# Expert output scratch: clearing the overflow rows of `y_d`, and the matching store counts in the scalar, sync and pool programs

A Trainium2 kernel in raw Bass, reviewed for correctness before it was run.

## The reference

~~~python
import math
import jax
import jax.numpy as jnp
from jax import lax
import numpy as np
D_MODEL = 1024
BATCH = 1
SEQ = 512
DEPTH = 1
DEC_BATCH = 1
DEC_SEQ = 256
PAST_LEN = 128
A_HEADS = 4
A_HD = 64
A_VD = 2 * A_HD
A_ROT = A_HD // 4
A_THETA = 500000.0
Q_BLOCK = 128
R_HEADS = 4
R_DK = 64
R_DV = 2 * R_DK
R_CHUNK = 128
R_THETA = 10000.0
N_GROUPS = 4
EXPERTS_PER_GROUP = 8
N_EXPERTS = N_GROUPS * EXPERTS_PER_GROUP
TOP_K = 2
D_EXPERT = 512
EXPERT_BLOCK = 256
EPS = 1e-6
A_QK_W = A_HEADS * 2 * A_HD
A_V_W = A_HEADS * A_VD
R_QK_W = R_HEADS * R_DK
R_V_W = R_HEADS * R_DV
IN_WIDTHS = (A_QK_W, A_QK_W, A_V_W, R_QK_W, R_QK_W, R_V_W, R_V_W, D_MODEL, D_MODEL)
D_IN = sum(IN_WIDTHS)
kernel_name = 'hybrid_diffattn_retention_hmoe'
def rmsnorm(x, g=None):
    xf = x.astype(jnp.float32)
    y = xf * lax.rsqrt(jnp.mean(xf * xf, axis=-1, keepdims=True) + EPS)
    if g is not None:
        y = y * g.astype(jnp.float32)
    return y.astype(x.dtype)
def partial_rotary(x, pos, rot_dim, theta):
    inv = theta ** (-jnp.arange(0, rot_dim, 2, dtype=jnp.float32) / rot_dim)
    ang = pos[:, None] * inv[None, :]
    cos = jnp.cos(ang)
    sin = jnp.sin(ang)
    xf = x.astype(jnp.float32)
    half = rot_dim // 2
    x1 = xf[..., :half]
    x2 = xf[..., half:rot_dim]
    out = jnp.concatenate([x1 * cos - x2 * sin, x2 * cos + x1 * sin, xf[..., rot_dim:]], axis=-1)
    return out.astype(x.dtype)
def diff_attention(q, k, v, lam, subln_g, lam_init):
    B, S = q.shape[0], q.shape[1]
    pos = jnp.arange(S, dtype=jnp.float32)
    q = partial_rotary(jnp.transpose(q, (0, 2, 3, 1, 4)), pos, A_ROT, A_THETA)
    k = partial_rotary(jnp.transpose(k, (0, 2, 3, 1, 4)), pos, A_ROT, A_THETA)
    v = jnp.transpose(v, (0, 2, 1, 3))
    nb = S // Q_BLOCK
    qb = jnp.moveaxis(q.reshape(B, A_HEADS, 2, nb, Q_BLOCK, A_HD), 3, 0)
    scale = A_HD ** -0.5
    def one_block(qblk):
        s = jnp.einsum('bhcqd,bhckd->bhcqk', qblk, k, preferred_element_type=jnp.float32) * scale
        p = jax.nn.softmax(s, axis=-1)
        a = p[:, :, 0] - lam * p[:, :, 1]
        return jnp.einsum('bhqk,bhkv->bhqv', a.astype(v.dtype), v)
    o = lax.map(one_block, qb)
    o = jnp.transpose(o, (1, 0, 3, 2, 4)).reshape(B, S, A_HEADS, A_VD)
    o = rmsnorm(o, subln_g) * (1.0 - lam_init)
    return o.reshape(B, S, A_V_W)
def _decay_scan(u, decay, reverse):
    def step(state, u_i):
        return decay * state + u_i, state
    _, states = lax.scan(step, jnp.zeros_like(u[:, :, 0]), jnp.moveaxis(u, 2, 0), reverse=reverse)
    return jnp.moveaxis(states, 0, 2)
def retention(q, k, v, decay_f, decay_b):
    B, S = q.shape[0], q.shape[1]
    C = R_CHUNK
    n = S // C
    f32 = jnp.float32
    pos = jnp.arange(S, dtype=f32)
    qf = partial_rotary(jnp.transpose(q, (0, 2, 1, 3)).astype(f32), pos, R_DK, R_THETA)
    kf = partial_rotary(jnp.transpose(k, (0, 2, 1, 3)).astype(f32), pos, R_DK, R_THETA) * (R_DK ** -0.5)
    vf = jnp.transpose(v, (0, 2, 1, 3)).astype(f32)
    qc = qf.reshape(B, R_HEADS, n, C, R_DK)
    kc = kf.reshape(B, R_HEADS, n, C, R_DK)
    vc = vf.reshape(B, R_HEADS, n, C, R_DV)
    lgf = -jnp.exp(decay_f.astype(f32))[:, None]
    lgb = -jnp.exp(decay_b.astype(f32))[:, None]
    idx = jnp.arange(C, dtype=f32)
    rel = idx[:, None] - idx[None, :]
    mask = (jnp.where(rel >= 0, jnp.exp(lgf[:, :, None] * jnp.maximum(rel, 0.0)), 0.0)
            + jnp.where(rel < 0, jnp.exp(lgb[:, :, None] * jnp.maximum(-rel, 0.0)), 0.0))
    s = jnp.einsum('bhncd,bhnmd->bhncm', qc, kc) * mask[None, :, None]
    y = jnp.einsum('bhncm,bhnmv->bhncv', s, vc)
    uf = jnp.einsum('bhncd,bhncv->bhndv', kc * jnp.exp(lgf * (C - 1 - idx))[None, :, None, :, None], vc)
    sf = _decay_scan(uf, jnp.exp(lgf * C)[:, :, None], reverse=False)
    y = y + jnp.einsum('bhncd,bhndv->bhncv', qc * jnp.exp(lgf * (idx + 1))[None, :, None, :, None], sf)
    ub = jnp.einsum('bhncd,bhncv->bhndv', kc * jnp.exp(lgb * idx)[None, :, None, :, None], vc)
    sb = _decay_scan(ub, jnp.exp(lgb * C)[:, :, None], reverse=True)
    y = y + jnp.einsum('bhncd,bhndv->bhncv', qc * jnp.exp(lgb * (C - idx))[None, :, None, :, None], sb)
    y = rmsnorm(y.reshape(B, R_HEADS, S, R_DV))
    return jnp.transpose(y, (0, 2, 1, 3)).reshape(B, S, R_V_W).astype(v.dtype)
def token_mixer(xn, w_in, lam_q1, lam_k1, lam_q2, lam_k2, subln_g, ret_decay_f, ret_decay_b,
                w_pa, w_pb, w_out, lam_init):
    B, S, _ = xn.shape
    f32 = jnp.float32
    z = jnp.einsum('bsd,de->bse', xn, w_in)
    qa, ka, va, qr, kr, vr, gr, ga, gb = jnp.split(z, np.cumsum(IN_WIDTHS)[:-1].tolist(), axis=-1)
    lam = (jnp.exp(jnp.sum(lam_q1.astype(f32) * lam_k1.astype(f32)))
           - jnp.exp(jnp.sum(lam_q2.astype(f32) * lam_k2.astype(f32))) + lam_init)
    oa = diff_attention(qa.reshape(B, S, A_HEADS, 2, A_HD), ka.reshape(B, S, A_HEADS, 2, A_HD),
                        va.reshape(B, S, A_HEADS, A_VD), lam, subln_g, lam_init)
    ob = retention(qr.reshape(B, S, R_HEADS, R_DK), kr.reshape(B, S, R_HEADS, R_DK),
                   vr.reshape(B, S, R_HEADS, R_DV), ret_decay_f, ret_decay_b)
    ob = jax.nn.silu(gr) * ob
    merged = jax.nn.sigmoid(ga) * (oa @ w_pa) + jax.nn.sigmoid(gb) * (ob @ w_pb)
    return merged @ w_out
def hier_moe(xn, w_rg, b_rg, w_re, b_re, w1, w3, w2):
    B, S, D = xn.shape
    f32 = jnp.float32
    xt = xn.reshape(-1, D)
    T = xt.shape[0]
    lg = jnp.einsum('td,dg->tg', xt, w_rg, preferred_element_type=f32) + b_rg.astype(f32)
    pg_top, g_sel = lax.top_k(jax.nn.softmax(lg, axis=-1), 1)
    le = jnp.einsum('td,gde->tge', xt, w_re, preferred_element_type=f32) + b_re.astype(f32)
    le = jnp.take_along_axis(le, g_sel[:, :, None], axis=1)[:, 0]
    pe_top, e_sel = lax.top_k(jax.nn.softmax(le, axis=-1), TOP_K)
    gate = pg_top * pe_top / jnp.sum(pe_top, axis=-1, keepdims=True)
    expert_id = (g_sel * EXPERTS_PER_GROUP + e_sel).reshape(-1)
    A = T * TOP_K
    tok = jnp.repeat(jnp.arange(T, dtype=jnp.int32), TOP_K)
    g_flat = gate.reshape(-1)
    order = jnp.argsort(expert_id)
    e_s = expert_id[order]
    tok_s = tok[order]
    g_s = g_flat[order]
    counts = jnp.bincount(expert_id, length=N_EXPERTS)
    start = jnp.cumsum(counts) - counts
    padded = (counts + EXPERT_BLOCK - 1) // EXPERT_BLOCK * EXPERT_BLOCK
    pend = jnp.cumsum(padded)
    pstart = pend - padded
    dest = pstart[e_s] + (jnp.arange(A, dtype=jnp.int32) - start[e_s])
    n_blocks = -(-A // EXPERT_BLOCK) + N_EXPERTS
    P = n_blocks * EXPERT_BLOCK
    slot_tok = jnp.zeros((P,), jnp.int32).at[dest].set(tok_s)
    slot_gate = jnp.zeros((P,), f32).at[dest].set(g_s)
    block_start = jnp.arange(n_blocks, dtype=pend.dtype) * EXPERT_BLOCK
    block_expert = jnp.minimum(jnp.searchsorted(pend, block_start, side='right'), N_EXPERTS - 1)
    def run_block(args):
        toks, gts, e = args
        xb = xt[toks]
        h = jax.nn.silu(xb @ w1[e]) * (xb @ w3[e])
        return (h @ w2[e]) * gts[:, None].astype(xt.dtype)
    yb = lax.map(run_block, (slot_tok.reshape(n_blocks, EXPERT_BLOCK),
                             slot_gate.reshape(n_blocks, EXPERT_BLOCK), block_expert))
    out = jnp.zeros_like(xt).at[slot_tok].add(yb.reshape(P, D))
    return out.reshape(B, S, D)
def trunk(x, attn_norm_g, w_in, lam_q1, lam_k1, lam_q2, lam_k2, subln_g, ret_decay_f, ret_decay_b,
          w_pa, w_pb, w_out, ffn_norm_g, w_rg, b_rg, w_re, b_re, w1, w3, w2, final_norm_g):
    for l in range(DEPTH):
        lam_init = 0.8 - 0.6 * math.exp(-0.3 * l)
        x = x + token_mixer(rmsnorm(x, attn_norm_g[l]), w_in[l], lam_q1[l], lam_k1[l], lam_q2[l],
                            lam_k2[l], subln_g[l], ret_decay_f[l], ret_decay_b[l], w_pa[l], w_pb[l],
                            w_out[l], lam_init)
        x = x + hier_moe(rmsnorm(x, ffn_norm_g[l]), w_rg[l], b_rg[l], w_re[l], b_re[l],
                         w1[l], w3[l], w2[l])
    return rmsnorm(x, final_norm_g)
def setup_inputs(seed: int = 0) -> dict:
    key = jax.random.key(seed)
    ks = jax.random.split(key, 24)
    f32 = jnp.float32
    def nrm(k, shape, scale):
        return jax.random.normal(k, shape, f32) * scale
    base_decay = jnp.log(-jnp.log1p(-(2.0 ** (-5.0 - jnp.arange(R_HEADS, dtype=f32)))))
    return {
        'x_prompt': nrm(ks[0], (BATCH, SEQ, D_MODEL), 1.0),
        'x_sample': nrm(ks[1], (DEC_BATCH, DEC_SEQ, D_MODEL), 1.0),
        'attn_norm_g': 1.0 + nrm(ks[2], (DEPTH, D_MODEL), 0.02),
        'w_in': nrm(ks[3], (DEPTH, D_MODEL, D_IN), D_MODEL ** -0.5),
        'lam_q1': nrm(ks[4], (DEPTH, A_HD), 0.1),
        'lam_k1': nrm(ks[5], (DEPTH, A_HD), 0.1),
        'lam_q2': nrm(ks[6], (DEPTH, A_HD), 0.1),
        'lam_k2': nrm(ks[7], (DEPTH, A_HD), 0.1),
        'subln_g': 1.0 + nrm(ks[8], (DEPTH, A_VD), 0.02),
        'ret_decay_f': base_decay[None, :] + nrm(ks[9], (DEPTH, R_HEADS), 0.05),
        'ret_decay_b': base_decay[None, :] + nrm(ks[10], (DEPTH, R_HEADS), 0.05),
        'w_pa': nrm(ks[11], (DEPTH, A_V_W, D_MODEL), A_V_W ** -0.5),
        'w_pb': nrm(ks[12], (DEPTH, R_V_W, D_MODEL), R_V_W ** -0.5),
        'w_out': nrm(ks[13], (DEPTH, D_MODEL, D_MODEL), D_MODEL ** -0.5),
        'ffn_norm_g': 1.0 + nrm(ks[14], (DEPTH, D_MODEL), 0.02),
        'w_rg': nrm(ks[15], (DEPTH, D_MODEL, N_GROUPS), D_MODEL ** -0.5),
        'b_rg': nrm(ks[16], (DEPTH, N_GROUPS), 0.01),
        'w_re': nrm(ks[17], (DEPTH, N_GROUPS, D_MODEL, EXPERTS_PER_GROUP), D_MODEL ** -0.5),
        'b_re': nrm(ks[18], (DEPTH, N_GROUPS, EXPERTS_PER_GROUP), 0.01),
        'w1': nrm(ks[19], (DEPTH, N_EXPERTS, D_MODEL, D_EXPERT), D_MODEL ** -0.5),
        'w3': nrm(ks[20], (DEPTH, N_EXPERTS, D_MODEL, D_EXPERT), D_MODEL ** -0.5),
        'w2': nrm(ks[21], (DEPTH, N_EXPERTS, D_EXPERT, D_MODEL), D_EXPERT ** -0.5),
        'final_norm_g': 1.0 + nrm(ks[22], (D_MODEL,), 0.02),
    }
def reference(x_prompt, x_sample, attn_norm_g, w_in, lam_q1, lam_k1, lam_q2, lam_k2, subln_g,
              ret_decay_f, ret_decay_b, w_pa, w_pb, w_out, ffn_norm_g, w_rg, b_rg, w_re, b_re,
              w1, w3, w2, final_norm_g):
    y_prompt = trunk(x_prompt, attn_norm_g, w_in, lam_q1, lam_k1, lam_q2, lam_k2, subln_g,
                     ret_decay_f, ret_decay_b, w_pa, w_pb, w_out, ffn_norm_g, w_rg, b_rg, w_re,
                     b_re, w1, w3, w2, final_norm_g)
    y_sample = trunk(x_sample, attn_norm_g, w_in, lam_q1, lam_k1, lam_q2, lam_k2, subln_g,
                     ret_decay_f, ret_decay_b, w_pa, w_pb, w_out, ffn_norm_g, w_rg, b_rg, w_re,
                     b_re, w1, w3, w2, final_norm_g)
    return (y_prompt, y_sample)
_drawn_inputs = setup_inputs
def setup_inputs(seed=0):
    import zlib
    import numpy as np
    out = dict(_drawn_inputs(seed))
    spreads = {}
    factors = {'subln_g': 2.948,
     'b_rg': 15.713,
     'b_re': 7.74,
     'final_norm_g': 22.544,
     'ffn_norm_g': 2.703}
    for name, (base, spread) in spreads.items():
        noise = np.random.default_rng([zlib.crc32(name.encode()), seed]).standard_normal(out[name].shape)
        drawn = base * np.exp(spread * noise) if base else spread * noise
        out[name] = jnp.asarray(drawn.astype(out[name].dtype))
    for name, factor in factors.items():
        out[name] = (out[name] * factor).astype(out[name].dtype)
    return out
~~~

## The kernel before

This version passed the check below.

Parts that the change does not touch are left out, as marked.

~~~python
from contextlib import ExitStack
import concourse.bass as bass
from concourse import mybir
F32 = mybir.dt.float32
F32R = mybir.dt.float32r
I32 = mybir.dt.int32
U32 = mybir.dt.uint32
ALU = mybir.AluOpType
ACT = mybir.ActivationFunctionType
AX = mybir.AxisListType
P = 128
D = 1024
KC = D // P
SEQS = (512, 256)
T = sum(SEQS)
NT = T // P
H = 4
HD = 64
VD = 128
D_IN = 5120
NCH = D_IN // 512
C_Q, C_V, C_R, C_VR, C_GR, C_GA, C_GB = 0, 1024, 1536, 2048, 2560, 3072, 4096
NG, EPG = 4, 8
NE = NG * EPG
FF = 512
CAP = 64
MAXB = T // CAP
NOV = (2 * T) // (CAP + 1)
NB = NE + NOV
EW = 12288
EPS = 1e-6
LAM_INIT = 0.8 - 0.6
KB = 1024
RELW = 7 * P
PIECE = 2048
RAWS = 6
HLS = 4
ZP = 2 * NCH
PP = 8
PRE = ZP + PP
P_HI = (3, 0, 1, 2)
P_LO = (0, 1, 2, 3)
# ... lines 43 to 49 left out
NCST = _n
def constants():
# ... lines 52 to 57 left out
    put("ident", np.eye(P))
    put("tri", (i[:, None] < i[None, :]).astype(np.float32))
    put("ones", 1.0)
    put("rel", np.arange(RELW)[None, :] - 3 * P - i[:, None])
    for rot, theta, cn, sn in ((16, 500000.0, "cosA", "sinA"), (64, 10000.0, "cosR", "sinR")):
        inv = np.float32(theta) ** (-np.arange(0, rot, 2, dtype=np.float32) / np.float32(rot))
        inv = inv.astype(np.float32)
        ang = (np.arange(512, dtype=np.float32)[:, None] * inv[None, :]).astype(np.float32)
        for f, n in ((np.cos, cn), (np.sin, sn)):
            v = f(ang.astype(np.float64)).astype(np.float32).reshape(4, P, rot // 2)
            put(n, v.transpose(1, 0, 2).reshape(P, -1))
    e = np.arange(NE)
    put("ecap", e * CAP)
    put("grank", NG - np.arange(NG))
    put("erank", EPG - e % EPG)
    put("iota", np.arange(P))
    put("thr", CAP * np.arange(1, MAXB))
    put("half", (i // CAP)[:, None])
    put("tok", i[:, None] + P * np.arange(NT)[None, :])
    return t
def hybrid_layer(nc, A):
    ctx = ExitStack()
    base = (nc.sbuf_base + 63) // 64 * 64
    RAW_O, HL_O, D_O, E_O = 0, 48 * KB, 112 * KB, 160 * KB
# ... lines 82 to 93 left out
    CST_O = E_O
    cst = at("cst", CST_O, [P, NCST])
    W_O = CST_O + (NCST * 4 + 63) // 64 * 64
    off = [W_O]
    def small(name, shape, dt=F32):
        n = 4
        for s in shape[1:]:
# ... lines 101 to 103 left out
        return t
    gn1 = small("gn1", [P, KC])
    ssq = small("ssq", [P, 32])
    rstd = small("rstd", [P, 32])
    rs_a = small("rs_a", [P, 32])
    gsub = small("gsub", [P, 1])
    lamv = small("lamv", [P, 4])
    decay = small("decay", [P, 8])
    mx = small("mx", [P, 2, 2])
    nm = small("nm", [P, 2, 2])
    sume = small("sume", [P, 2, 2])
    rc = small("rc", [P, 2, 2])
    gates = small("gates", [P, 2, NT])
    slotf = small("slotf", [P, 2, NT])
    sloti = small("sloti", [P, 2, NT], U32)
    idxt = small("idxt", [P, NB + 1], I32)
    gq = small("gq", [P, 4, NT, NG])
    v6 = small("v6", [P, 9, NT])
    nbi = small("nbi", [1, 2], I32)
    served = small("served", [1, NB + 1], I32)
    bcol = small("bcol", [P, 8])
    idxb = small("idxb", [P, 1], I32)
    sdum = small("sdum", [P, 1])
    F_O = off[0]
    FREE = 212800 - F_O
    assert FREE >= 36 * KB + 2400, FREE
    xin = at("xin", F_O, [P, NT, D])
    zst = [at(f"zst{s}", F_O + 24 * KB + s * 2 * KB, [P, 512]) for s in range(4)]
    junk = at("junk", F_O + 32 * KB, [P, D])
    sqx = [at(f"sqx{s}", F_O + (24 + 4 * s) * KB, [P, D]) for s in range(2)]
    lamr = at("lamr", F_O + 36 * KB, [P, 4, HD])
    rt_v = at("rt_v", F_O + 32 * KB, [P, 4, 128])
    rt_p = at("rt_p", F_O + 36 * KB, [P, 4, 128])
    zqk = [at("zqk0", F_O, [P, 4, 1024]), at("zqk1", RAW_O, [P, 2, 1024])]
    zr = [at("zr0", F_O + 16 * KB, [P, 4, 512]), at("zr1", RAW_O + 8 * KB, [P, 2, 512])]
    zv = [at("zv0", HL_O + 24 * KB, [P, 4, 512]), at("zv1", RAW_O + 12 * KB, [P, 2, 512])]
    zvr = [at("zvr0", HL_O + 32 * KB, [P, 4, 512]), at("zvr1", RAW_O + 16 * KB, [P, 2, 512])]
    zgr = [at("zgr0", HL_O + 40 * KB, [P, 4, 512]), at("zgr1", RAW_O + 20 * KB, [P, 2, 512])]
    silu = [at("silu0", HL_O + 48 * KB, [P, 4, 512]), at("silu1", HL_O + 56 * KB, [P, 2, 512])]
    sqj = at("sqj", HL_O + 60 * KB, [P, 4, VD])
    qkT = at("qkT", HL_O, [P, 2, H, 512])
    rqkT = at("rqkT", HL_O + 16 * KB, [P, 2, 2, 512])
    wdec = at("wdec", RAW_O + 32 * KB, [P, H, RELW])
    prob = [at(f"prob{s}", F_O + s * 4 * KB, [P, 2, 512]) for s in range(2)]
    att = [at(f"att{s}", F_O + 8 * KB + s * 2 * KB, [P, 512]) for s in range(2)]
    attT = [at(f"attT{s}", F_O + 12 * KB + s * 2 * KB, [P, 512]) for s in range(2)]
    smk = [at(f"smk{s}", F_O + 16 * KB + s * 2 * KB, [P, 512]) for s in range(2)]
    oun = [at("oun0", F_O + 20 * KB, [P, 4, 512]), at("oun1", RAW_O, [P, 2, 512])]
    yun = [at("yun0", F_O + 28 * KB, [P, 4, 512]), at("yun1", RAW_O + 4 * KB, [P, 2, 512])]
    mg = at("mg", F_O, [P, NT, D])
    gat = [at(f"gat{s}", F_O + (24 + 4 * s) * KB, [P, 2, 512]) for s in range(2)]
    prd = [at(f"prd{s}", F_O + 32 * KB + s * 2 * KB, [P, 512]) for s in range(2)]
    xres = at("xres", F_O + 24 * KB, [P, D])
    g2 = at("g2", D_O + 40 * KB, [P, D])
    rT = at("rT", D_O + 44 * KB, [P, KC, P])
    rrow = [at(f"rrow{s}", F_O + (28 + 4 * s) * KB, [P, D]) for s in range(2)]
    wrt = at("wrt", F_O + 36 * KB, [P, KC, NG + NE])
    brt = at("brt", F_O + 36 * KB + 1280, [P, NG + NE])
    lg = at("lg", F_O + 36 * KB + 1536, [P, NT, NG + NE])
    sel = at("sel", D_O + 1 * KB, [P, NT, NE])
    A1 = at("A1", D_O + 2 * KB, [P, NT, NE])
# ... lines 165 to 168 left out
    nov = at("nov", D_O + 7 * KB, [P, NE])
    run = at("run", D_O + 7 * KB + 128, [P, 2, NE // 2 + NE])
    first = at("first", D_O + 7 * KB + 512, [P, NE])
    last_row = at("last_row", D_O + 7 * KB + 640, [P, NE])
    bt = at("bt", D_O + 8 * KB, [P, (MAXB - 1) * NE])
    sbf = at("sbf", D_O + 9 * KB + 640, [P, 2, 2, NT])
    Bt = at("Bt", D_O + 10 * KB, [P, 2 * NT, NB + 1])
    Rt = at("Rt", D_O + 13 * KB, [P, NT, P])
    ehi, elo = whi, wlo
    rawe = at("rawe", RAW_O, [P, 2 * EW])
    cur13 = [at("cur13a", HL_O + 48 * KB, [P, 2, PIECE]), at("cur13b", F_O, [P, 2, PIECE])]
    cur2 = at("cur2", F_O + 16 * KB, [P, 2 * PIECE])
    xT = at("xT", D_O, [P, 4, P])
    hT = at("hT", D_O + 2 * KB, [P, 2, P])
# ... lines 183 to 190 left out
    ps = [ctx.enter_context(nc.psum_tensor(f"ps{i}", [P, 512], F32)) for i in range(8)]
# ... lines 192 to 195 left out
    z_d = nc.dram_tensor("z_scratch", [T, D_IN], F32, kind="Internal").ap()
    xn_d = nc.dram_tensor("xn_scratch", [T, D], F32, kind="Internal").ap()
    xn_halves = xn_d.rearrange("t (h n) -> (t h) n", h=2)
    y_d = nc.dram_tensor("y_scratch", [NB * CAP, D], F32, kind="Internal").ap()
    def sem(name):
        return ctx.enter_context(nc.semaphore(name))
    with ctx:
# ... lines 203 to 286 left out
        s_cw2 = sem("s_cw2")
        s_ga = sem("s_ga")
        s_gb = sem("s_gb")
        s_gc = sem("s_gc")
        s_gx = sem("s_gx")
        s_idx = sem("s_idx")
        s_tx = sem("s_tx")
        s_xt = sem("s_xt")
        s_13 = sem("s_13")
        s_sge = sem("s_sge")
        s_hm = sem("s_hm")
        s_hh = sem("s_hh")
        s_hT = sem("s_hT")
        s_hTc = sem("s_hTc")
        s_y = sem("s_y")
        s_yc = sem("s_yc")
        s_ys = sem("s_ys")
        s_md = sem("s_md")
        s_g1 = [sem(f"s_g1{t}") for t in range(NT)]
        s_c2 = sem("s_c2")
        s_sq3 = sem("s_sq3")
        s_rstd3 = sem("s_rstd3")
        s_ym = sem("s_ym")
        s_yf = sem("s_yf")
        s_yl = sem("s_yl")
        s_gf = sem("s_gf")
        s_out = sem("s_out")
        block = ctx.enter_context(nc.Block())
        x_tiles = [A["x_prompt"][0, t * P:(t + 1) * P, :] for t in range(4)] + \
                  [A["x_sample"][0, t * P:(t + 1) * P, :] for t in range(2)]
        o_tiles = [A["y_prompt"][0, t * P:(t + 1) * P, :] for t in range(4)] + \
                  [A["y_sample"][0, t * P:(t + 1) * P, :] for t in range(2)]
        w_in = A["w_in"][0].rearrange("(p c) n -> p c n", c=KC)
        w_out = A["w_out"][0].rearrange("(p c) n -> p c n", c=KC)
        w_pab = [A[n][0].rearrange("(h p) n -> p h n", p=P) for n in ("w_pa", "w_pb")]
        e_w = [A[n][0].rearrange("e (h p c) f -> e p h (c f)", h=2, p=P) for n in ("w1", "w3", "w2")]
        O_BANK = ((2, 3, 2, 3), (5, 7, 4, 6))
        def expert_of(eng, b):
            return eng.value_load(served[0:1, bass.ds(b, 1)], min_val=0, max_val=NE)
        SEQ_T0 = (0, 4)
        SEQ_NT = (4, 2)
        ITS = [(s, h, qt) for s in range(2) for h in range(H) for qt in range(SEQ_NT[s])]
        def rotary(eng, link, v, half, cs, sn, tmp):
            groups = v.shape[1]
            x1, x2_ = v[:, :, 0:half], v[:, :, half:2 * half]
            cb, sb = (a.unsqueeze(1).to_broadcast([P, groups, half]) for a in (cs, sn))
            r = [tmp[:, k, :].rearrange("p (g d) -> p g d", d=half) for k in range(4)]
            eng.tensor_tensor(r[0], x1, cb, ALU.mult)
# ... lines 335 to 337 left out
            eng.tensor_tensor(x1, r[0], r[1], ALU.subtract)
            link(eng.tensor_tensor(x2_, r[2], r[3], ALU.add))
        @block.sync
        def _(sp):
# ... lines 342 to 361 left out
            def z_pieces(i):
                for j in range(4):
                    sp.wait_ge(s_lo, 4 * i + (j - 3))
                    z_piece(i, j)
            with sp.Fori(1, NCH // 2 - 1) as i:
                z_pieces(i)
            def z_rows(s, dst, c0, n, done):
# ... lines 369 to 407 left out
            sp.wait_ge(s_oTl, 8)
            gate_half(0)
            gate_half(1)
            sp.wait_ge(s_ry, 24)
            sp.wait_ge(s_o, 24)
            sp.wait_ge(s_silu, 2)
            p_piece(4)
            p_piece(5)
            gate_half(2)
            sp.wait_ge(s_oT, 16)
            p_piece(3)
            for k in range(3, 2 * NT):
                gate_half(k)
                if k in (4, 6):
                    p = 4 + k // 2
                    sp.wait_ge(s_lo, ZP + p - 5)
                    p_piece(p)
            sp.wait_ge(s_mgd, 2 * NT)
            sp.dma_start(g2[:, :], A["ffn_norm_g"].partition_broadcast(P)[:, 0, :]).then_inc(s_rp, 16)
            sp.dma_start(wrt[:, :, 0:NG], A["w_rg"][0].rearrange("(p c) g -> p c g", c=KC)).then_inc(s_rp, 16)
            for g in range(NG):
                sp.dma_start(wrt[:, :, NG + g * EPG:NG + (g + 1) * EPG],
                             A["w_re"][0, g].rearrange("(p c) e -> p c e", c=KC)).then_inc(s_rp, 16)
            sp.dma_start(brt[:, 0:NG], A["b_rg"].partition_broadcast(P)[:, 0, :]).then_inc(s_rp, 16)
            sp.dma_start(brt[:, NG:NG + NE],
                         A["b_re"].rearrange("a g e -> a (g e)").partition_broadcast(P)[:, 0, :]).then_inc(s_rp, 16)
            for t in range(NT):
                if t == 0:
                    sp.wait_ge(s_mgd, 2 * NT)
                else:
                    sp.wait_ge(s_x2, 2 * t)
                sp.dma_start(xres[:, :], x_tiles[t]).then_inc(s_xr, 16)
            def weight(e, par, k, done):
                c = par * EW + k * 2 * PIECE
                sp.dma_start(rawe[:, c:c + 2 * PIECE].rearrange("p (h n) -> p h n", h=2),
                             e_w[k][bass.ds(e, 1)][0]).then_inc(done[par], 16)
            def expert(e, par):
                if not isinstance(e, int):
                    sp.wait_ge(s_c13, 2 * e - 2)
                weight(e, par, 0, s_w1)
                weight(e, par, 1, s_w3)
                if not isinstance(e, int):
                    sp.wait_ge(s_cw2, e - 1)
                weight(e, par, 2, s_w2)
# ... lines 452 to 454 left out
            expert(1, 1)
            with sp.Fori(1, NE // 2) as i:
                expert(2 * i, 0)
                expert(2 * i + 1, 1)
# ... lines 459 to 468 left out
        def _(pe):
# ... lines 470 to 486 left out
            def z_chunk(i, m):
                for t in range(NT):
                    if isinstance(i, int) and m == 0:
                        pe.wait_ge(s_nth, 2 * t + 2)
                        pe.wait_ge(s_ntl, 2 * t + 2)
# ... lines 492 to 514 left out
            def to_columns(s):
                for g in range(12):
                    G = 12 * s + g
# ... lines 518 to 525 left out
            def outputs_to_columns(s, b, h):
                O = 8 * s + 4 * b + h
# ... lines 528 to 543 left out
            def attend(s, i0):
                nt = SEQ_NT[s]
                S = nt * P
# ... lines 547 to 747 left out
        def _(act):
            def hi_piece(slot_raw, use, slot, freed=None):
                act.wait_ge(s_raw[slot_raw], 16 * use)
                if freed is not None:
# ... lines 752 to 816 left out
            def columns_out(s):
                S = SEQ_NT[s] * P
# ... lines 819 to 831 left out
            def attend(s, i0):
                nt = SEQ_NT[s]
                S = nt * P
# ... lines 835 to 959 left out
            act.sem_inc(s_ga, 1)
            act.sem_inc(s_gb, 1)
            act.wait_ge(s_cw2, 1)
            act.sem_inc(s_gc, 1)
            act.wait_ge(s_re, 1)
            act.activation(gq[:, 1, :, :], gq[:, 0, :, :], ACT.Exp).then_inc(s_re, 1)
            act.activation(v6[:, 3, :], v6[:, 2, :], ACT.Exp).then_inc(s_re, 1)
            act.wait_ge(s_nb, 1)
            nb = act.value_load(nbi[0:1, 0:1], min_val=NE, max_val=NB)
            def gate_half_of_hidden(b):
                act.wait_ge(s_13, b + 1)
                act.wait_ge(s_hh, b + 1)
                act.activation(sg[:, :], ps[0][:, 0:256], ACT.Sigmoid).then_inc(s_sge, 1)
            def hidden_out(b):
                act.wait_ge(s_hT, b + 2)
                act.activation(hT[:, :, :].rearrange("p k n -> p (k n)"), ps[1][:, 0:256], ACT.Copy).then_inc(s_hTc, 1)
            def rows_out(b):
                act.wait_ge(s_y, b + 1)
                if not isinstance(b, int):
                    act.wait_ge(s_ys, 32 * b)
                act.activation(ystage[:, :], ps[6][:, :], ACT.Copy).then_inc(s_yc, 1)
            act.sem_inc(s_yc, 1)
            act.activation(sdum[:, :], cst[:, 0:1], ACT.Sigmoid)
            gate_half_of_hidden(0)
            hidden_out(0)
            def step(b):
                act.activation(sdum[:, :], cst[:, 0:1], ACT.Sigmoid)
                e0, e = expert_of(act, b - 1), expert_of(act, b)
                gate_half_of_hidden(b)
                rows_out(b - 1)
                hidden_out(b)
                with act.If(e > e0):
                    act.wait_ge(s_w2[0], 16 * (e // 2) + 16)
                    act.wait_ge(s_w2[1], 16 * ((e + 1) // 2))
                    act.activation(cur2[:, :], rawe[:, bass.ds((e % 2) * EW + 4 * PIECE, 2 * PIECE)],
                                   ACT.Copy).then_inc(s_cw2, 1)
                act.wait_ge(s_cw2, e + 1)
                act.sem_inc(s_gc, 1)
            step(1)
            with act.Fori(2, nb) as b:
                step(b)
            rows_out(act.value_load(nbi[0:1, 1:2], min_val=NE - 1, max_val=NB - 1))
            for t in range(NT):
                act.wait_ge(s_c2, t + 1)
                if t >= 2:
                    act.wait_ge(s_sq3, t - 1)
                act.activation(fj[t % 2][:, :], x2[:, t, :], ACT.Square, accum_out=ssq[:, t:t + 1]).then_inc(s_sq3, 1)
                for u in {3: (0, 1), NT - 1: (2,)}.get(t, ()):
                    act.wait_ge(s_rstd3, 1 + u // 2)
                    act.mul(yo[u][:, :], x2[:, u, :], rstd[:, u:u + 1]).then_inc(s_ym, 1)
        @block.vector
        def _(dve):
            n_link = [0]
            def link(ins):
                n_link[0] += 1
                ins.then_inc(s_dv, 1)
                dve.wait_ge(s_dv, n_link[0])
            def lo_piece(slot_raw, slot, q, slot_hi=None):
                dve.wait_ge(s_hi, q)
                hi = ehi[slot if slot_hi is None else slot_hi]
                dve.tensor_tensor(elo[slot][:, :], raw[slot_raw][:, :], hi[:, :].bitcast(F32),
                                  ALU.subtract).then_inc(s_lo, 1)
            def rsqrt(c0, c1, n_mean, link):
                v, y, a = ssq[:, c0:c1], rstd[:, c0:c1], rs_a[:, c0:c1]
                link(dve.tensor_scalar(v, v, 1.0 / n_mean, EPS, ALU.mult, ALU.add))
                link(dve.tensor_scalar(a.bitcast(I32), v.bitcast(I32), 1, None, ALU.arith_shift_right))
                link(dve.tensor_scalar(y.bitcast(I32), a.bitcast(I32), -1.0, float(0x5f3759df), ALU.mult, ALU.add))
                for _ in range(3):
                    link(dve.scalar_tensor_tensor(out=a, in0=y, scalar=-0.5, in1=y, op0=ALU.mult, op1=ALU.mult))
                    link(dve.tensor_tensor(a, a, v, ALU.mult))
                    link(dve.scalar_tensor_tensor(out=y, in0=a, scalar=1.5, in1=y, op0=ALU.add, op1=ALU.mult))
            dve.wait_ge(s_par, 16 * 8)
            for k in range(2):
                link(dve.tensor_tensor_reduce(out=lamr[:, 2 * k, :], in0=lamr[:, 2 * k, :], in1=lamr[:, 2 * k + 1, :],
                                              scale=1.0, scalar=0.0, op0=ALU.mult, op1=ALU.add,
                                              accum_out=lamv[:, k:k + 1]))
            dve.sem_inc(s_lame, 1)
            dve.wait_ge(s_lame, 2)
            link(dve.tensor_tensor(lamv[:, 0:1], lamv[:, 3:4], lamv[:, 2:3], ALU.subtract))
            link(dve.tensor_scalar(lamv[:, 0:1], lamv[:, 0:1], -LAM_INIT, None, ALU.add))
            link(dve.tensor_scalar(gsub[:, :], gsub[:, :], 1.0 - LAM_INIT, None, ALU.mult))
            dve.sem_inc(s_gsub, 1)
            dve.wait_ge(s_decay, 1)
            link(dve.tensor_scalar(decay[:, 0:4], decay[:, 0:4], -1.0, None, ALU.mult))
            dve.wait_ge(s_x[1], 16)
            link(dve.tensor_tensor_reduce(out=sqx[1][:, :], in0=xin[:, 1, :], in1=xin[:, 1, :], scale=1.0, scalar=0.0,
                                          op0=ALU.mult, op1=ALU.add, accum_out=ssq[:, 1:2]))
            dve.wait_ge(s_sq, 1)
            rsqrt(0, 2, D, link)
# ... lines 1049 to 1051 left out
            def input_gain(n):
# ... lines 1053 to 1056 left out
                dve.tensor_tensor(half_columns(n), ps[4 + n % 4][:, :].rearrange("p (c k) -> p c k", k=P),
                                  gn1[:, 4 * (n % 2):4 * (n % 2) + 4].unsqueeze(2).to_broadcast([P, 4, P]),
                                  ALU.mult).then_inc(s_ntc, 1)
            def input_columns(t):
# ... lines 1061 to 1097 left out
            def attend(s, i0):
                nt = SEQ_NT[s]
                S = nt * P
# ... lines 1101 to 1112 left out
                def weights(n):
# ... lines 1114 to 1120 left out
                    dve.scalar_tensor_tensor(out=att[n % 2][:, 0:S], in0=prob[n % 2][:, 1, 0:S],
                                             scalar=rc[:, n % 2, 1:2], in1=prob[n % 2][:, 0, 0:S],
                                             op0=ALU.mult, op1=ALU.add).then_inc(s_a, 1)
                def decayed(n):
                    _, h, kt = ITS[n]
# ... lines 1126 to 1131 left out
                def outputs(n):
                    _, h, qt = ITS[n]
                    dve.wait_ge(s_o, n + 1)
                    dve.tensor_scalar(oun[s][:, qt, h * VD:(h + 1) * VD], ps[5][:, (n % 4) * VD:(n % 4 + 1) * VD],
                                      rc[:, n % 2, 0:1], None, ALU.mult).then_inc(s_oc, 1)
                    if qt == nt - 1:
                        dve.wait_ge(s_ry, n + 1)
# ... lines 1139 to 1197 left out
            for n in range(4 * NT):
# ... lines 1199 to 1206 left out
                else:
# ... lines 1208 to 1210 left out
                    dve.wait_ge(s_pm, n + 1)
                    dve.tensor_tensor(dst, dst, prd[k % 2][:, :], ALU.add).then_inc(s_mgd, 1)
                if n in (1, 3):
                    for h in range(H):
# ... lines 1215 to 1230 left out
            def route_logits(t):
                dve.wait_ge(s_lg, t + 1)
                dve.tensor_tensor(lg[:, t, :], ps[2][:, 0:NG + NE], brt[:, :], ALU.add).then_inc(s_rx, 1)
            merged_lo(0)
            merge_lo(6)
            merge_lo(7)
            for t in range(NT):
# ... lines 1238 to 1240 left out
                for n in range(2):
                    dve.wait_ge(s_w, 2 * t + n + 1)
                    dve.tensor_tensor(x2[:, t, n * 512:(n + 1) * 512], ps[6 + n][:, :],
                                      xres[:, n * 512:(n + 1) * 512], ALU.add).then_inc(s_x2, 1)
                dve.wait_ge(s_sq2, t + 1)
                rsqrt(t, t + 1, D, link)
# ... lines 1247 to 1252 left out
            def choose(a, b):
# ... lines 1254 to 1269 left out
                link(dve.tensor_tensor(sel[:, a:b, :].rearrange("p t (g e) -> p t g e", e=EPG),
                                       lg[:, a:b, NG:].rearrange("p t (g e) -> p t g e", e=EPG),
                                       g[:, 3, :, :].unsqueeze(3).to_broadcast([P, nt, NG, EPG]), ALU.add))
                def pick(out, top):
                    vals, t = sel[:, a:b, :], t1[:, a:b, :]
                    link(dve.tensor_reduce(top, vals, AX.X, ALU.max))
                    link(dve.tensor_tensor(t, vals, b32(top), ALU.is_equal))
                    link(dve.tensor_tensor(t, t, C("erank").unsqueeze(1).to_broadcast([P, nt, NE]), ALU.mult))
                    link(dve.tensor_reduce(v[:, 4, :], t, AX.X, ALU.max))
                    link(dve.tensor_tensor(out, t, b32(v[:, 4, :]), ALU.is_equal))
                pick(A1[:, a:b, :], v[:, 5, :])
                link(dve.scalar_tensor_tensor(out=sel[:, a:b, :], in0=A1[:, a:b, :], scalar=-BIG, in1=sel[:, a:b, :],
                                              op0=ALU.mult, op1=ALU.add))
                pick(A2[:, a:b, :], v[:, 6, :])
                link(dve.tensor_tensor(Ab[:, a:b, :], A1[:, a:b, :], A2[:, a:b, :], ALU.add))
            BIG = 1.0e30
            choose(0, NT - 1)
            route_logits(NT - 1)
            choose(NT - 1, NT)
            dve.sem_inc(s_Ab, 1)
            link(dve.memset(run[:, :, :], 0.0))
            link(dve.tensor_tensor(v6[:, 2, :], v6[:, 6, :], v6[:, 5, :], ALU.subtract))
            dve.sem_inc(s_re, 1)
            dve.wait_ge(s_rk, 1)
            cnt = ps[3][:, NT * NE:(NT + 1) * NE]
            over = bt[:, 0:NE * (MAXB - 1)].rearrange("p (e j) -> p e j", j=MAXB - 1)
            link(dve.tensor_tensor(over, cnt.unsqueeze(2).to_broadcast([P, NE, MAXB - 1]),
                                   C("thr").unsqueeze(1).to_broadcast([P, NE, MAXB - 1]), ALU.is_gt))
            link(dve.tensor_reduce(nov[:, :], over, AX.X, ALU.add))
            Z0 = NE // 2
            link(dve.tensor_copy(run[:, 0, Z0:], nov[:, :]))
            a, d = 0, 1
            while d < NE:
                link(dve.tensor_tensor(run[:, 1 - a, Z0:], run[:, a, Z0:], run[:, a, Z0 - d:Z0 + NE - d], ALU.add))
                a, d = 1 - a, 2 * d
            incl = run[:, a, Z0:]
            link(dve.tensor_tensor(first[:, :], incl, nov[:, :], ALU.subtract))
            link(dve.scalar_tensor_tensor(out=first[:, :], in0=first[:, :], scalar=float(CAP), in1=C("ecap"),
                                          op0=ALU.mult, op1=ALU.add))
            rank = ps[3][:, 0:NT * NE].rearrange("p (t e) -> p t e", e=NE)
            link(dve.tensor_tensor(t1[:, :, :], rank, first[:, :].unsqueeze(1).to_broadcast([P, NT, NE]), ALU.add))
            for k, Ak in enumerate((A1, A2)):
                link(dve.tensor_tensor(t2[:, :, :], t1[:, :, :], Ak[:, :, :], ALU.mult))
                link(dve.tensor_reduce(slotf[:, k, :], t2[:, :, :], AX.X, ALU.add))
            link(dve.tensor_copy(sloti[:, :, :], slotf[:, :, :]))
            bp = bt[:, 0:4 * NT].bitcast(U32).rearrange("p (a k t) -> p a k t", a=2, k=2)
            dve.tensor_scalar(bp[:, 0, :, :], sloti[:, :, :], 6, None, ALU.logical_shift_right)
            link(dve.tensor_scalar(bp[:, 1, :, :], sloti[:, :, :], CAP - 1, None, ALU.bitwise_and))
            link(dve.tensor_copy(sbf[:, :, :, :], bp))
            here = C("tok")[:, 0:1]
            link(dve.scalar_tensor_tensor(out=last_row[:, :], in0=here.to_broadcast([P, NE]), scalar=float(CAP),
                                          in1=first[:, :], op0=ALU.mult, op1=ALU.subtract))
            link(dve.tensor_scalar(t2[:, 0, :], last_row[:, :], 0.0, None, ALU.is_ge))
            link(dve.tensor_reduce(bcol[:, 2:3], t2[:, 0, :], AX.X, ALU.add))
            link(dve.tensor_scalar(bcol[:, 0:1], bcol[:, 2:3], -1.0, None, ALU.add))
            dve.sem_inc(s_bc, 1)
            for q in range(2 * NT):
                k, t = q // NT, q % NT
                if q >= NT:
                    dve.wait_ge(s_tbm, q - NT + 1)
                dve.tensor_scalar(Rt[:, t, :].rearrange("p (h n) -> p h n", h=2),
                                  C("iota")[:, 0:CAP].unsqueeze(1).to_broadcast([P, 2, CAP]), sbf[:, 1, k, t:t + 1], None, ALU.is_equal)
                dve.tensor_scalar(Bt[:, q, :], C("iota")[:, 0:NB + 1], sbf[:, 0, k, t:t + 1],
                                  C("tok")[:, t:t + 1], ALU.is_equal, ALU.mult).then_inc(s_tb, 1)
            link(dve.tensor_scalar(nbi[:, 0:1], run[0:1, a, Z0 + NE - 1:Z0 + NE], float(NE), None, ALU.add))
            link(dve.tensor_scalar(nbi[:, 1:2], run[0:1, a, Z0 + NE - 1:Z0 + NE], float(NE - 1), None, ALU.add))
            dve.wait_ge(s_br, 1)
            link(dve.tensor_copy(served[:, :], ps[5][0:1, 0:NB + 1]))
            dve.wait_ge(s_tbm, 2 * NT)
            link(dve.tensor_scalar(idxt[:, :], ps[4][:, 0:NB + 1], 2.0, C("half"), ALU.mult, ALU.add))
            dve.sem_inc(s_nb, 1)
            dve.wait_ge(s_re, 3)
            link(dve.tensor_reduce(v6[:, 7, :], gq[:, 1, :, :], AX.X, ALU.add))
            link(dve.tensor_scalar(v6[:, 8, :], v6[:, 3, :], 1.0, None, ALU.add))
            link(dve.tensor_tensor(v6[:, 7, :], v6[:, 7, :], v6[:, 8, :], ALU.mult))
            link(dve.reciprocal(gates[:, 0, :], v6[:, 7, :]))
            link(dve.tensor_tensor(gates[:, 1, :], gates[:, 0, :], v6[:, 3, :], ALU.mult))
            nb = dve.value_load(nbi[0:1, 0:1], min_val=NE, max_val=NB)
            def columns_of_rows(b):
                dve.wait_ge(s_tx, b + 1)
                if not isinstance(b, int):
                    dve.wait_ge(s_13, b)
                dve.tensor_copy(xT[:, :, :].rearrange("p c k -> p (c k)"), ps[2][:, :]).then_inc(s_xt, 1)
            def hidden(b):
# ... lines 1354 to 1358 left out
            def next_up(b):
                e, e1 = expert_of(dve, b), expert_of(dve, b + 1)
                columns_of_rows(b + 1)
                hidden(b)
                with dve.If(e1 > e):
                    for k in (s_w1, s_w3):
                        dve.wait_ge(k[0], 16 * (e1 // 2) + 16)
# ... lines 1366 to 1375 left out
            columns_of_rows(0)
            with dve.Fori(0, nb - 1) as b:
                next_up(b)
            hidden(nb - 1)
            def last_norm(a, b):
                dve.wait_ge(s_sq3, b)
                rsqrt(a, b, D, link)
                dve.sem_inc(s_rstd3, 1)
            for t in range(NT):
                dve.wait_ge(s_g1[t], 32)
                link(dve.scalar_tensor_tensor(out=x2[:, t, :], in0=ya[t][0][:, :], scalar=gates[:, 0, t:t + 1],
                                              in1=x2[:, t, :], op0=ALU.mult, op1=ALU.add))
                dve.scalar_tensor_tensor(out=x2[:, t, :], in0=ya[t][1][:, :], scalar=gates[:, 1, t:t + 1],
                                         in1=x2[:, t, :], op0=ALU.mult, op1=ALU.add).then_inc(s_c2, 1)
                if t == 2:
                    last_norm(0, 2)
# ... lines 1392 to 1397 left out
        def _(pool):
            def z_store(i, u):
                pool.wait_ge(s_zev, 12 * i + (u + 1))
                pool.dma_start(z_d[(u % 6) * P:(u % 6 + 1) * P, bass.ds(i * 1024 + (u // 6) * 512, 512)],
                               zst[u % 4][:, :]).then_inc(s_zst[u % 4], 16)
            with pool.Fori(0, NCH // 2) as i:
                for u in range(12):
                    z_store(i, u)
# ... lines 1406 to 1408 left out
                ins.then_inc(s_pl, 1)
                pool.wait_ge(s_pl, n_link[0])
            def rotary_r(s, t):
                for k in range(2):
                    rotary(pool, link, zr[s][:, t, k * 256:(k + 1) * 256].rearrange("p (g d) -> p g d", d=HD), 32,
                           C("cosR")[:, t * 32:(t + 1) * 32], C("sinR")[:, t * 32:(t + 1) * 32], rt_p)
            def silu_steps(s):
                pool.wait_ge(s_sg, s + 1)
                pool.tensor_tensor(silu[s][:, :, :], silu[s][:, :, :], zgr[s][:, :, :], ALU.mult).then_inc(s_silu, 1)
            silu_steps(0)
            pool.wait_ge(s_zlq[1], 32)
            pool.wait_ge(s_warg, 1)
            for t in range(2):
                rotary(pool, link, zqk[1][:, t, :].rearrange("p (g d) -> p g d", d=HD), 8,
                       C("cosA")[:, t * 8:(t + 1) * 8], C("sinA")[:, t * 8:(t + 1) * 8], rt_p)
                rotary_r(1, t)
            pool.sem_inc(s_rotp, 1)
            silu_steps(1)
            pool.wait_ge(s_hi, ZP + 1)
            pool.tensor_tensor(elo[P_LO[0]][:, :], raw[3][:, :], ehi[P_HI[0]][:, :].bitcast(F32),
                               ALU.subtract).then_inc(s_lo, 1)
            for t in range(NT):
                pool.wait_ge(s_rr, t + 1)
                pool.dma_start(xn_d[t * P:(t + 1) * P, :], rrow[t % 2][:, :]).then_inc(s_rst[t % 2], 16)
            for k in range(2):
                pool.wait_ge(s_rst[k], 16 * NT // 2)
            pool.wait_ge(s_nb, 1)
            nb = pool.value_load(nbi[0:1, 0:1], min_val=NE, max_val=NB)
            def gather(b):
                pool.tensor_copy(idxb[:, :], idxt[:, bass.ds(b, 1)]).then_inc(s_ic, 1)
                pool.wait_ge(s_ic, b + 1)
                pool.sem_inc(s_idx, 1)
                pool.indirect_dma_start(out=xg[:, :], out_offset=None, in_=xn_halves,
                                        in_offset=bass.IndirectOffsetOnAxis(ap=idxb[:, 0:1], axis=0)).then_inc(s_gx, 16)
            def store(b):
                pool.wait_ge(s_yc, b + 2)
                for u in range(2):
                    pool.dma_start(y_d[bass.ds(b * CAP, CAP), u * 512:(u + 1) * 512],
                                   ystage[u * CAP:(u + 1) * CAP, :]).then_inc(s_ys, 16)
            gather(0)
            pool.wait_ge(s_tx, 1)
            gather(1)
            with pool.Fori(0, nb - 1) as b:
                pool.wait_ge(s_tx, b + 2)
                pool.wait_ge(s_gx, 16 * b + 32)
                gather(b + 2)
                store(b)
            store(nb - 1)
            pool.wait_ge(s_ys, 32 * nb)
            pool.wait_ge(s_gx, 16 * nb + 16)
            pool.sem_inc(s_md, 1)
            for t in range(NT):
                for k in range(2):
                    pool.indirect_dma_start(out=ya[t][k][:, :], out_offset=None, in_=y_d,
                                            in_offset=bass.IndirectOffsetOnAxis(ap=sloti[:, k, t:t + 1], axis=0)
                                            ).then_inc(s_g1[t], 16)
            pool.wait_ge(s_gf, 16)
            for t in range(3):
                pool.wait_ge(s_ym, t + 1)
                pool.tensor_tensor(yo[t][:, :], yo[t][:, :], gf[:, :], ALU.mult).then_inc(s_yf, 1)
_INS = ['x_prompt', 'x_sample', 'attn_norm_g', 'w_in', 'lam_q1', 'lam_k1', 'lam_q2', 'lam_k2', 'subln_g',
        'ret_decay_f', 'ret_decay_b', 'w_pa', 'w_pb', 'w_out', 'ffn_norm_g', 'w_rg', 'b_rg', 'w_re', 'b_re',
        'w1', 'w3', 'w2', 'final_norm_g']
_OUTS = [('y_prompt', (1, 512, D)), ('y_sample', (1, 256, D))]
def kernel(**inputs):
    import numpy as _np
    import concourse.bacc as _bacc
    from concourse import mybir as _mybir
    from concourse.bass_utils import run_bass_kernel_spmd as _run
    nc = _bacc.Bacc("TRN2", target_bir_lowering=False, num_devices=1)
    arrays, aps = {}, {}
    for name in _INS + ["consts"]:
        a = constants() if name == "consts" else _np.ascontiguousarray(inputs[name])
        arrays[f"in_{name}"] = a
        aps[name] = nc.dram_tensor(f"in_{name}", a.shape, _mybir.dt.from_np(a.dtype), kind="ExternalInput").ap()
    for name, shape in _OUTS:
        aps[name] = nc.dram_tensor(f"out_{name}", shape, _mybir.dt.float32, kind="ExternalOutput").ap()
# ... lines 1486 to 1489 left out
~~~

## The change

The overflow part of the expert output scratch, rows `NE * CAP` to `NB * CAP` of `y_d`, is cleared to zero before any expert block is stored. The pool engine fills a small `zrow` tile and writes it out with two broadcast DMAs while the attention phase runs. Those DMAs count on `s_ys`, so every later wait on that semaphore moves up by 32. With a non-zero first wait, the scalar engine's peeled first trip and its second entry in `nbi` are no longer needed, and the loop becomes a plain `Fori(1, nb)`.

~~~diff
--- before.py
+++ after.py
@@ -118,9 +118,9 @@
     sloti = small("sloti", [P, 2, NT], U32)
     idxt = small("idxt", [P, NB + 1], I32)
     gq = small("gq", [P, 4, NT, NG])
     v6 = small("v6", [P, 9, NT])
-    nbi = small("nbi", [1, 2], I32)
+    nbi = small("nbi", [1, 1], I32)
     served = small("served", [1, NB + 1], I32)
     bcol = small("bcol", [P, 8])
     idxb = small("idxb", [P, 1], I32)
     sdum = small("sdum", [P, 1])
@@ -130,8 +130,9 @@
     xin = at("xin", F_O, [P, NT, D])
     zst = [at(f"zst{s}", F_O + 24 * KB + s * 2 * KB, [P, 512]) for s in range(4)]
     junk = at("junk", F_O + 32 * KB, [P, D])
     sqx = [at(f"sqx{s}", F_O + (24 + 4 * s) * KB, [P, D]) for s in range(2)]
+    zrow = at("zrow", F_O + 36 * KB, [P, 256])
     lamr = at("lamr", F_O + 36 * KB, [P, 4, HD])
     rt_v = at("rt_v", F_O + 32 * KB, [P, 4, 128])
     rt_p = at("rt_p", F_O + 36 * KB, [P, 4, 128])
     zqk = [at("zqk0", F_O, [P, 4, 1024]), at("zqk1", RAW_O, [P, 2, 1024])]
@@ -301,8 +302,9 @@
         s_y = sem("s_y")
         s_yc = sem("s_yc")
         s_ys = sem("s_ys")
         s_md = sem("s_md")
+        s_zr = sem("s_zr")
         s_g1 = [sem(f"s_g1{t}") for t in range(NT)]
         s_c2 = sem("s_c2")
         s_sq3 = sem("s_sq3")
         s_rstd3 = sem("s_rstd3")
@@ -422,8 +424,9 @@
                     p = 4 + k // 2
                     sp.wait_ge(s_lo, ZP + p - 5)
                     p_piece(p)
             sp.wait_ge(s_mgd, 2 * NT)
+            sp.wait_ge(s_ys, 32)
             sp.dma_start(g2[:, :], A["ffn_norm_g"].partition_broadcast(P)[:, 0, :]).then_inc(s_rp, 16)
             sp.dma_start(wrt[:, :, 0:NG], A["w_rg"][0].rearrange("(p c) g -> p c g", c=KC)).then_inc(s_rp, 16)
             for g in range(NG):
                 sp.dma_start(wrt[:, :, NG + g * EPG:NG + (g + 1) * EPG],
@@ -974,16 +977,15 @@
                 act.wait_ge(s_hT, b + 2)
                 act.activation(hT[:, :, :].rearrange("p k n -> p (k n)"), ps[1][:, 0:256], ACT.Copy).then_inc(s_hTc, 1)
             def rows_out(b):
                 act.wait_ge(s_y, b + 1)
-                if not isinstance(b, int):
-                    act.wait_ge(s_ys, 32 * b)
+                act.wait_ge(s_ys, 32 * b + 32)
                 act.activation(ystage[:, :], ps[6][:, :], ACT.Copy).then_inc(s_yc, 1)
             act.sem_inc(s_yc, 1)
             act.activation(sdum[:, :], cst[:, 0:1], ACT.Sigmoid)
             gate_half_of_hidden(0)
             hidden_out(0)
-            def step(b):
+            with act.Fori(1, nb) as b:
                 act.activation(sdum[:, :], cst[:, 0:1], ACT.Sigmoid)
                 e0, e = expert_of(act, b - 1), expert_of(act, b)
                 gate_half_of_hidden(b)
                 rows_out(b - 1)
@@ -994,12 +996,9 @@
                     act.activation(cur2[:, :], rawe[:, bass.ds((e % 2) * EW + 4 * PIECE, 2 * PIECE)],
                                    ACT.Copy).then_inc(s_cw2, 1)
                 act.wait_ge(s_cw2, e + 1)
                 act.sem_inc(s_gc, 1)
-            step(1)
-            with act.Fori(2, nb) as b:
-                step(b)
-            rows_out(act.value_load(nbi[0:1, 1:2], min_val=NE - 1, max_val=NB - 1))
+            rows_out(nb - 1)
             for t in range(NT):
                 act.wait_ge(s_c2, t + 1)
                 if t >= 2:
                     act.wait_ge(s_sq3, t - 1)
@@ -1331,9 +1330,8 @@
                                   C("iota")[:, 0:CAP].unsqueeze(1).to_broadcast([P, 2, CAP]), sbf[:, 1, k, t:t + 1], None, ALU.is_equal)
                 dve.tensor_scalar(Bt[:, q, :], C("iota")[:, 0:NB + 1], sbf[:, 0, k, t:t + 1],
                                   C("tok")[:, t:t + 1], ALU.is_equal, ALU.mult).then_inc(s_tb, 1)
             link(dve.tensor_scalar(nbi[:, 0:1], run[0:1, a, Z0 + NE - 1:Z0 + NE], float(NE), None, ALU.add))
-            link(dve.tensor_scalar(nbi[:, 1:2], run[0:1, a, Z0 + NE - 1:Z0 + NE], float(NE - 1), None, ALU.add))
             dve.wait_ge(s_br, 1)
             link(dve.tensor_copy(served[:, :], ps[5][0:1, 0:NB + 1]))
             dve.wait_ge(s_tbm, 2 * NT)
             link(dve.tensor_scalar(idxt[:, :], ps[4][:, 0:NB + 1], 2.0, C("half"), ALU.mult, ALU.add))
@@ -1423,8 +1421,14 @@
                        C("cosA")[:, t * 8:(t + 1) * 8], C("sinA")[:, t * 8:(t + 1) * 8], rt_p)
                 rotary_r(1, t)
             pool.sem_inc(s_rotp, 1)
             silu_steps(1)
+            pool.memset(zrow[:, :], 0.0).then_inc(s_zr, 1)
+            pool.wait_ge(s_zr, 1)
+            rest = y_d[NE * CAP:NB * CAP, :].rearrange("(e r) (q c) -> (r q) e c", r=32, c=256)
+            for u in range(2):
+                pool.dma_start(rest[:, u * NOV:(u + 1) * NOV, :],
+                               zrow[:, :].unsqueeze(1).to_broadcast([P, NOV, 256])).then_inc(s_ys, 16)
             pool.wait_ge(s_hi, ZP + 1)
             pool.tensor_tensor(elo[P_LO[0]][:, :], raw[3][:, :], ehi[P_HI[0]][:, :].bitcast(F32),
                                ALU.subtract).then_inc(s_lo, 1)
             for t in range(NT):
@@ -1453,9 +1457,9 @@
                 pool.wait_ge(s_gx, 16 * b + 32)
                 gather(b + 2)
                 store(b)
             store(nb - 1)
-            pool.wait_ge(s_ys, 32 * nb)
+            pool.wait_ge(s_ys, 32 * nb + 32)
             pool.wait_ge(s_gx, 16 * nb + 16)
             pool.sem_inc(s_md, 1)
             for t in range(NT):
                 for k in range(2):
~~~

## The check

The check is the build for the chip, then a run in the instruction-level simulator with its race detector on. The run must end, and the outputs must be finite and agree with the reference within bounds. The ways it can end:

A. it passes
B. a data race: two accesses to the same memory (SBUF, PSUM or DRAM) that nothing orders, a PSUM bank conflict among them
C. a semaphore race: a wait that different increments can meet, or an increment or clear that is not ordered with a wait and can change what the wait sees
D. deadlock or hang: instructions wait on each other for ever, whether the build finds the cycle, the simulator stops, or the run times out
E. NaN or inf turns up in an output or on the way
F. wrong values: finite, but they differ from the reference by more than the check allows
G. a read of memory that was never written or still holds another tile's data, or an access out of bounds
H. the build refuses the kernel: no space, an operand or instruction that the hardware rules do not allow, or a check of the builder such as low-precision accumulation
I. the chip stops the program with an error

## The review, before the run

**`zrow` overlay (highest risk).** `zrow` takes 1 KB per partition at `F_O + 36 * KB`, shared with `lamr`, `rt_p` and `wrt`.
- `lamr` is dead by then. `rt_p` already overwrites it in the version that passed.
- `rt_p` is pool scratch. The `x1` subtract reads `r[0]` and `r[1]`, exactly the bytes of `zrow`. The last op of each `rotary` is linked, and the pool waits on `s_pl` before going on. The next `rotary` call already reuses `r[0]` under the same order, so the memset has the same cover.
- `wrt` is 8 × 36 × 4 = 1152 bytes and does overlap. The new `sp.wait_ge(s_ys, 32)` precedes its load. `brt` (+1280) and `lg` (+1536) do not overlap.
- `junk`, `prd`, `yun0` and `rrow` all end at 36 KB.

**Memset to DMA.** `pool.memset(zrow[:, :], 0.0).then_inc(s_zr, 1)` is followed by `pool.wait_ge(s_zr, 1)`. The wait is needed, because a DMA does not follow the Q7 cores' program order. `s_zr` has one increment and one wait. All 256 columns are written, so no NaN is copied.

**Shapes.** `NOV` = 1536 // 65 = 23 and `NB` = 55. The slice has 23 × 64 = 1472 rows, so `e` = 46, `r` = 32, `q` = 4, `c` = 256. The strides of `r` (1024) and `q` (256, count 4) merge into 128 steps of 256. `rest` is therefore [128, 46, 256], and the two slices of 23 cover it once. The source [128, 23, 256] has a zero step in the middle, which a source may have. No destination element is named twice. Each DMA has 2944 runs of 1 KB, about 184 per engine over 16 engines, which is a modest descriptor load.

**`s_ys` counts.** The fill gives 2 × 16 = 32, and each `store(b)` gives another 32.
- `rows_out(b)` waits for `32 * b + 32`: the fill plus stores 0 to b-1. That is what overwriting `ystage` requires.
- The last call, `rows_out(nb - 1)`, needs 32·nb, which is the fill plus nb-1 stores.
- The pool's final wait, `32 * nb + 32`, covers the fill plus nb stores.
- Each wait asks for the full sum of everything that can be outstanding. The Trainium skill (DMA: Bandwidth & Descriptors) says only the full count proves the data landed.
- A store cannot help meet the SP's wait for 32. `store(0)` needs `s_yc` at 2, hence `rows_out(0)`, which itself waits for 32.

**DRAM order on `y_d`.** The fill and a store to a block at or above 32 write the same rows. The fill's completion reaches the scalar engine through `s_ys`, then the pool through `s_yc`, before any store is issued. The final gathers follow the pool's `s_ys` wait.

**Deadlock.** The fill follows `silu_steps(1)` and waits only on its own memset. The SP's new wait sits after `s_mgd` reaches `2 * NT`, by which time the gated values of the second sequence have been consumed. The fill needs nothing issued after the SP's wait, so no cycle appears.

**Scalar loop.** The body of `Fori(1, nb)` is the old `step`. At b = 1, `expert_of(act, b - 1)` reads `served[0]`, `rows_out(0)` waits for `s_y` at 1, and `hidden_out(1)` waits for 3, as in the peeled trip; the wait for `s_ys` at 32 is new. `nb` is at least 32, so the loop runs. The derived value `nb - 1` is already used in `hidden(nb - 1)` and `store(nb - 1)`. Nothing shown reads `nbi[:, 1:2]` any more.

**`s_lo`.** The pool's low-part subtraction now comes after the fill is issued. It still waits for `s_hi` at `ZP + 1`, so the semaphore order is unchanged.

**Numerics.** The zeros lie only in rows that a store replaces or that no slot names. Results should equal those of the earlier version.

**Least trust:** the shared bytes at `F_O + 36 * KB`, together with any unshown wait on `s_ys` that might have kept its old count. The shown `s_ys` waits agree, and the shown tenants of those bytes are ordered.

Chances: A 0.87, B 0.04, C 0.02, D 0.02, E 0.01, F 0.01, G 0.01, H 0.02, I 0.00.

Forecast: A

## The result

The version passed the check. It also gave the right result on a Trainium2 chip.

## An earlier try

An earlier version of this change failed with a data race:

~~~text
RaceCondition: Single-core race (core 0)
WRITE(wrt_147) without proper synchronization with prior op READ(zrow_105) that updates s_ys to 32, but this WRITE only waited on s_ys >= 0. Both are SDMA packets (numbered per (queue, engine) ring, over the whole run, in the order their producers registered them): prior is packets on SWDGE queue 0 (qPoolDynamic) engines 0,1,2,3,4,5,6,7,8,9,10,11,12,13,14,15 (#61 on engine 0); current is packets on HWDGE queue of SP (qSPDynamicHW) engines 0,1,2,3,4,5,6,7,8,9,10,11,12,13,14,15 (#66 on engine 0): different DMA queues, and nothing but a waited semaphore orders packets across queues. Remedy: wait  [cut]
Prior Instruction I-5393 :  PL DMACopy out=[dt.float32@y_scratch_set+2850816:[[256, 128], [32768, 23], [1, 256]]] in=[dt.float32@zrow_105_set:[[256, 128], [0, 23], [1, 256]]] queue=qPoolDynamic mode=Copy oob_is_err=True cce_op=AluOpType.bypass single_packet=False ant_dge_precooked=False  update:S[s_ys]+=16
[cut]
~~~

From that version to this one:

~~~diff
--- before.py
+++ after.py
@@ -419,18 +419,19 @@
             sp.wait_ge(s_oT, 16)
             p_piece(3)
             for k in range(3, 2 * NT):
                 gate_half(k)
                 if k in (4, 6):
                     p = 4 + k // 2
                     sp.wait_ge(s_lo, ZP + p - 5)
                     p_piece(p)
             sp.wait_ge(s_mgd, 2 * NT)
+            sp.wait_ge(s_ys, 32)
             sp.dma_start(g2[:, :], A["ffn_norm_g"].partition_broadcast(P)[:, 0, :]).then_inc(s_rp, 16)
             sp.dma_start(wrt[:, :, 0:NG], A["w_rg"][0].rearrange("(p c) g -> p c g", c=KC)).then_inc(s_rp, 16)
             for g in range(NG):
                 sp.dma_start(wrt[:, :, NG + g * EPG:NG + (g + 1) * EPG],
                              A["w_re"][0, g].rearrange("(p c) e -> p c e", c=KC)).then_inc(s_rp, 16)
             sp.dma_start(brt[:, 0:NG], A["b_rg"].partition_broadcast(P)[:, 0, :]).then_inc(s_rp, 16)
             sp.dma_start(brt[:, NG:NG + NE],
                          A["b_re"].rearrange("a g e -> a (g e)").partition_broadcast(P)[:, 0, :]).then_inc(s_rp, 16)
             for t in range(NT):
~~~

## Which parts matter

Each of these was run through the same check:

- the change without its part at lines 426 to 979 (from `sp.dma_start(g2[:, :], A["ffn_norm_g"].partition_broadcast(P)[:, 0, :]`) of the kernel before: failed with a data race ("RaceCondition: Single-core race (core 0) / WRITE(wrt_147) without proper synchronization with prior op READ(zrow_105) that updates s_ys to 32, but this WRITE only waited on s_ys >= 0. Both are SDMA packets (numbered per (queue, engine) ring, over the whole run, in the order their producers registered them): prior is packets on SWDGE queue 0 (qPoolDynamic) engines 0,1,2,3,4,5,6,7,8,9,10,11,12,13,14,15 (#61 on engine 0); current is packets on HWDGE queue of SP (qSPDynamicHW) engines 0,1,2,3,4,5,6,7,8,9,10,11,12,13,14,15 (#66 on engine 0): different DMA que")
- the change without its part at lines 1427 to 1457 (from `pool.wait_ge(s_hi, ZP + 1)`) of the kernel before: deadlocked ("DeadlockException: Deadlock detected! / simulate(): machine quiescent with 42 timeline(s) still parked — deadlock: /   core 0 I-2200: parked on DeviceAcquire { device: Engine { engine: PE, component: WAIT_STAGE }, role: OTHER, parts: DeviceParts { mask: 65535, mode: 0 } }")

## Why

**`zrow` under `wrt` is the place that decides.** `zrow` is 1 KB per partition at `F_O + 36 * KB`. `wrt` starts at the same byte and is 8 × 36 × 4 = 1152 bytes, so it covers all of `zrow`. The reader of `zrow` is the pair of fill DMAs on the pool's queue, and the writers of `wrt` are DMAs on the SP's queue. Only a waited semaphore orders the two.

The line that does it is `sp.wait_ge(s_ys, 32)`, placed after `sp.wait_ge(s_mgd, 2 * NT)` and before the `wrt` loads. The earlier try lacked it and raced: WRITE(wrt_147) against READ(zrow_105), "this WRITE only waited on s_ys >= 0". The prior instruction's output offset is 2850816, which is (32 × 64 + 23 × 32) × 1024, so it is the second fill DMA, `u = 1`. Leaving out lines 426 to 979 brings the same race back. That part also holds the edit to `rows_out`, but the try differs from this version, as far as printed, by the SP wait alone.

**The count 32 is the full sum.** Two DMAs add 16 each to `s_ys`. A wait for 16 could be met by a mixture of the two DMAs' engines, with part of `zrow` still unread (not run). No store can supply the missing count, because `store(0)` needs `s_yc` at 2. The first increment is the lone `act.sem_inc(s_yc, 1)`, and the second comes from `rows_out(0)`, which waits for `s_ys` at 32.

**The fill must come early on the pool.** In pool order the fill follows `silu_steps(1)`. It precedes the `s_rr` loop, `pool.wait_ge(s_nb, 1)` and the stores. In SP order the `s_ys` wait precedes the loads of `g2`, `wrt` and `brt`.

With lines 1427 to 1457 left out, no fill exists and only stores raise `s_ys`. Those stores stand behind `s_nb`, which the vector engine raises after routing. Routing needs `brt`, whose load stands behind the SP's wait. That run deadlocked. The printed message names only a parked PE timeline, so this chain is read from the code. A fill moved behind `pool.wait_ge(s_nb, 1)` would close the same circle (not run).

**`ystage` and `y_d`.** `rows_out(b)` waits for `32 * b + 32`, the fill plus stores 0 to b−1, before it overwrites `ystage`. With the old `32 * b` the fill would stand in for one store, and `ystage` could be rewritten while store b−1 still read it. The left-out run had that old wait but stopped at the `wrt` race, so this is not shown separately. The pool's last wait, `32 * nb + 32`, likewise covers the fill and all nb stores before the gathers.

**Memset to fill.** `.then_inc(s_zr, 1)` and `pool.wait_ge(s_zr, 1)` order the memset before the DMAs. Without them the race detector would find nothing that orders the DMAs after the memset (not run).

**Scalar loop.** The body of `Fori(1, nb)` at b = 1 makes the same calls as the peeled `step(1)`. Its waits differ in that `rows_out(0)` now waits for 32, which the fill supplies; `b` is now a loop value instead of a constant.

**Not settled.** By the shown code, the final gathers read only rows that a store has written, so the outputs do not test whether the zeros landed correctly. The runs also do not separate the waits in `rows_out` and at the pool's end from the rest of their parts.

## On a chip

The chip run gave the right result, but the outputs do not test the zeros themselves there either. A simulator pass by itself would not show how the chip times the fill's two DMAs, which share `s_ys`. The DMA skill page says that only the full increment proves the data has landed, and the code waits for the full 32.

## The review in hindsight

The review was right, and the deciding step was its overlay check. It computed `wrt` as 1152 bytes, saw that it overlaps `zrow`, and closed the point with "The new `sp.wait_ge(s_ys, 32)` precedes its load". The earlier try and the left-out run both show that this wait is what prevents the race.

Its count argument also holds: a store cannot help meet the SP's wait, because `store(0)` depends on `rows_out(0)`. The derived pattern [128, 46, 256] in slices of 23 matches the one in the tool message.

The deadlock paragraph was right but thin. It said the fill needs nothing issued after the SP's wait, without naming what would: the `s_rr` loop and `s_nb`, which come later in the pool's order. Naming them would have shown how the fill's position matters.

## What to carry to other kernels

When a small tile is laid over bytes that several other tenants use, list the later tenants and find the waited semaphore between the last read and the next write. Two DMA queues have no order of their own, and here one missing wait was a race. When new DMAs are added to an existing semaphore, recount every wait on it: each should ask for the full sum of the increments it is meant to cover, and no other increment should be able to help meet it, which here moved every wait up by 32. Then check that the new increments are issued before anything that depends on the engine now waiting for them, since the version without the fill deadlocked.
